# A change to a kernel

A Trainium2 kernel in raw Bass. Each change is traced through the code before it is run; then its result is given, and at the end why.

## The inputs

From the reference program:

~~~python
D_MODEL = 1024
BATCH = 1
SEQ = 256
DEPTH = 2
CTX_LEN = 256
GRID_W = 64
EPS = 1e-6
ROPE_THETA = 10000.0
Q_BLOCK = 128
M_HEADS = 4
M_DH = 96
M_WIDTH = M_HEADS * M_DH
M_CHUNK = 64
M_CONV = 3
A_HEADS = 6
A_KV = 2
A_DH = 64
A_WIDTH = A_HEADS * A_DH
L_HEADS = 4
L_NOPE = 64
L_ROPE = 32
L_QK = L_NOPE + L_ROPE
L_DV = 64
L_QRANK = 256
L_KVRANK = 128
L_WIDTH = L_HEADS * L_DV
MIX_WIDTH = M_WIDTH + A_WIDTH + L_WIDTH
IN_SIZES = (M_WIDTH, M_WIDTH, M_WIDTH, M_WIDTH, 4 * M_HEADS,
            A_WIDTH, A_KV * A_DH, A_KV * A_DH,
            L_QRANK, L_KVRANK, L_ROPE)
IN_WIDTH = sum(IN_SIZES)
D_FF = 3584
N_EXPERTS = 8
TOP_K = 2
F32 = jnp.float32
kernel_name = 'hybrid_mlstm_gqa_mla_prefix_dit'
_drawn_inputs = setup_inputs
def setup_inputs(seed: int = 0) -> dict:
    key = jax.random.key(seed)
    ks = iter(jax.random.split(key, 32))
    def nrm(shape, scale):
        return jax.random.normal(next(ks), shape, F32) * scale
    def gain(shape):
        return 1.0 + nrm(shape, 0.1)
    nd = (DEPTH + 1) // 2
    nm = DEPTH // 2
    d = D_MODEL
    gate_offset = jnp.tile(jnp.repeat(jnp.array([0.0, 3.0], F32), M_HEADS), 2)
    return {
        'x': nrm((BATCH, SEQ, d), 1.0),
        'c': nrm((BATCH, d), 1.0),
        'ctx': nrm((BATCH, CTX_LEN, d), 1.0),
        'c_ctx': nrm((d,), 1.0),
        'mod_w': nrm((DEPTH, d, 6 * d), 0.5 * d ** -0.5),
        'mod_b': nrm((DEPTH, 6 * d), 0.01),
        'norm_mix': gain((DEPTH, d)),
        'norm_ffn': gain((DEPTH, d)),
        'w_in': nrm((DEPTH, d, IN_WIDTH), d ** -0.5),
        'm_conv': nrm((DEPTH, M_CONV, 2 * M_WIDTH), M_CONV ** -0.5),
        'm_gate_b': gate_offset + nrm((DEPTH, 4 * M_HEADS), 0.5),
        'm_norm': gain((DEPTH, M_WIDTH)),
        'a_qnorm': gain((DEPTH, A_DH)),
        'a_knorm': gain((DEPTH, A_DH)),
        'l_cq_norm': gain((DEPTH, L_QRANK)),
        'l_ckv_norm': gain((DEPTH, L_KVRANK)),
        'l_wuq': nrm((DEPTH, L_QRANK, L_HEADS * L_QK), L_QRANK ** -0.5),
        'l_wukv': nrm((DEPTH, L_KVRANK, L_HEADS * (L_NOPE + L_DV)), L_KVRANK ** -0.5),
        'l_qnorm': gain((DEPTH, L_QK)),
        'l_knorm': gain((DEPTH, L_QK)),
        'w_out': nrm((DEPTH, MIX_WIDTH, d), MIX_WIDTH ** -0.5),
        'ffn_wg': nrm((nd, d, D_FF), d ** -0.5),
        'ffn_wu': nrm((nd, d, D_FF), d ** -0.5),
        'ffn_wd': nrm((nd, D_FF, d), D_FF ** -0.5),
        'moe_router': nrm((nm, d, N_EXPERTS), d ** -0.5),
        'moe_wg': nrm((nm, N_EXPERTS, d, D_FF), d ** -0.5),
        'moe_wu': nrm((nm, N_EXPERTS, d, D_FF), d ** -0.5),
        'moe_wd': nrm((nm, N_EXPERTS, D_FF, d), D_FF ** -0.5),
    }
def setup_inputs(seed=0):
    import zlib
    import numpy as np
    out = dict(_drawn_inputs(seed))
    spreads = {}
    factors = {'mod_b': 3.657,
     'm_norm': 2.774,
     'a_qnorm': 8.0,
     'a_knorm': 8.0,
     'l_cq_norm': 8.0,
     'l_ckv_norm': 6.788,
     'l_qnorm': 8.0,
     'l_knorm': 8.0}
    for name, (base, spread) in spreads.items():
        noise = np.random.default_rng([zlib.crc32(name.encode()), seed]).standard_normal(out[name].shape)
        drawn = base * np.exp(spread * noise) if base else spread * noise
        out[name] = jnp.asarray(drawn.astype(out[name].dtype))
    for name, factor in factors.items():
        out[name] = (out[name] * factor).astype(out[name].dtype)
    return out
~~~

## The kernel

This version passes the check below. Parts that the changes do not touch are left out, as marked.

~~~python
from contextlib import ExitStack
import numpy as np
import concourse.bass as bass
from concourse import mybir
F32 = mybir.dt.float32
F32R = mybir.dt.float32r
I32 = mybir.dt.int32
U32 = mybir.dt.uint32
ALU = mybir.AluOpType
ACT = mybir.ActivationFunctionType
AX = mybir.AxisListType
P = 128
NT = 4
TOK = NT * P
D = 1024
KT = D // P
EPS = 1e-6
DEPTH = 2
MH, MD = 4, 96
MW = MH * MD
AH, AKV, AD = 6, 2, 64
LH, NOPE, ROPE = 4, 64, 32
# ... lines 23 to 34 left out
C_TRI, C_ONE, C_IOTA, C_END = 1792, 1920, 2048, 2304
G_M, G_AQ, G_AK, G_LQ, G_LK, G_GB, G_END = 0, 384, 448, 512, 608, 704, 720
W_Q, W_K, W_OG, W_GQA, W_AVCQ, W_CKV, W_MV = (0, 384), (384, 384), (1152, 400), (1552, 512), (2064, 384), (2448, 160), (768, 384)
ROWS_OF_W = (W_AVCQ, W_CKV, W_OG, W_GQA, W_MV)
# ... lines 39 to 67 left out
        self.at = {}
    def add(self, name, bank):
        self.at[name] = (bank, self.count[bank])
# ... lines 71 to 85 left out
def plan_banks():
    plan = BankPlan()
# ... lines 88 to 93 left out
    for L in range(DEPTH):
# ... lines 95 to 124 left out
        for k in range(KT):
            plan.add(("outT", L, k), k % 4)
        for g in gs:
            for half in range(2):
                plan.add(("gateA", L, g, half), 4 + half)
        for half in range(2):
            for t in query_tiles(L):
                plan.add(("out", L, half, t), 4 * half + t)
        for k in range(KT):
            plan.add(("norm", L, "f", k), k % 4)
        if L == 0:
            for j in range(NJ):
                for kind in ("G", "U", "Y0", "Y1"):
                    for t in range(NT):
                        plan.add((kind, j, t), (0 if kind in ("G", "Y0") else 4) + t)
            for g in gs:
                for half in range(2):
                    plan.add(("gateF", L, g, half), 4 + half)
        else:
            for t in range(2):
                plan.add(("router", t), 4 + t)
            plan.add(("pos",), 4)
            for half in range(2):
                plan.add(("gateF", L, 1, half), 6 + half)
    return plan
# ... lines 150 to 172 left out
def build(nc, a, consts, out):
    plan = plan_banks()
# ... lines 175 to 178 left out
    with ExitStack() as ctx:
# ... lines 180 to 182 left out
        def sem(name):
            if name not in sems:
                sems[name] = ctx.enter_context(nc.semaphore(name))
            return sems[name]
# ... lines 187 to 191 left out
        def over(name, under, at, shape):
            return nc.alloc_sbuf_tensor_at(name, shape, F32R, offset=places[under] + 4 * at)
# ... lines 194 to 196 left out
        X = sb("X", [P, NT, D])
        hT = placed_sb("hT", [P, KT * TOK])
        bigA = placed_sb("bigA", [P, NT * D])
        bigB = placed_sb("bigB", [P, 8 * 512])
        cst = sb("cst", [P, C_END])
        gains = sb("gains", [P, DEPTH, G_END])
        scr = placed_sb("scr", [P, 2048])
        crow = sb("crow", [4, 2, 512])
        small = sb("small", [P, 360])
        modT = sb("modT", [P, DEPTH, 6, KT, 2])
        cvec = sb("cvec", [P, KT, 2])
# ... lines 208 to 210 left out
        def view(t, at, *dims):
            n = int(np.prod(dims))
            v = t[:, at:at + n]
# ... lines 214 to 218 left out
        PMO = view(mix, 0, NT, 400)
# ... lines 220 to 229 left out
        PROJ = {W_OG: PMO, W_GQA: PG, W_AVCQ: PAVCQ, W_CKV: PCKV, W_MV: PMV}
        HT = view(hT, 0, KT, TOK)
# ... lines 232 to 239 left out
        XN = view(bigA, 0, NT, D)
        OROW = XN
        QR = view(bigA, 0, NT, LH, LQK)
        KR = view(bigA, 1536, NT, LH, LQK)
        rows_f = view(bigA, 3072, 2, 512)
        rows_b = view(hT, 2560, 2, 512)
        MT = view(bigB, 0, 8, TOK)
        YACC = view(bigA, 0, NT, D)
        GBC_A = view(mix, 0, 2, D)
        TMPX = view(mix, 2048, 2, 512)
        TMPK = view(scr, 0, 2, 512)
        ACC = view(bigB, 0, 2, D)
        XTF = view(bigB, 2048, KT, P)
        YROW = view(bigB, 3072, D)
# ... lines 254 to 256 left out
        GBC_F = view(hT, 0, 2, D)
        SQ = view(scr, 0, NT, 512)
        SIL = view(scr, 0, 2, 512)
        H = view(scr, 1024, 512)
        SILF = view(scr, 0, NT, 512)
        MODROW = view(scr, 0, 2, 512)
        MODB = view(scr, 1024, 2, 512)
        ident = cst[:, C_ID:C_ID + P]
        HH, HL = over("HH", "hT", 0, [P, KT, TOK]), over("HL", "bigB", 0, [P, KT, TOK])
# ... lines 266 to 272 left out
        def tiny(n):
            at_small[0] += n
            assert at_small[0] <= 360
            return small[:, at_small[0] - n:at_small[0]]
        normG = tiny(32).rearrange("p (l w k) -> p l w k", l=2, w=2)
        cqG = tiny(6).rearrange("p (l k) -> p l k", l=2)
# ... lines 279 to 285 stand in the diff
        LG = tiny(16).rearrange("p (t e) -> p t e", t=2)
        RT = tiny(64).rearrange("p (k e) -> p k e", k=8)
        MX, IDXF = tiny(8), tiny(4)
        wts = tiny(4)
        TOT = tiny(8)
        rt = sb("rt", [P, 3, 2, 9])
        SELM, COMB, POS = rt[:, 0], rt[:, 1], rt[:, 2]
        OH = view(scr, 0, 2, 8)
        bank = [ctx.enter_context(nc.psum_tensor(f"bank{b}", [P, 512], F32)) for b in range(8)]
        bank_full = [sem(f"bank_full{b}") for b in range(8)]
# ... lines 296 to 299 left out
        def take_out(eng, name):
            b, n = plan.at[name]
            eng.wait_ge(bank_full[b], n + 1)
            return bank[b], bank_free[b]
        def evacuated(eng, name):
            b, n = plan.at[name]
            eng.wait_ge(bank_free[b], n + 1)
        FFN_STRIDE = 2
        def ffn_at(kind, j, t):
            b, n = plan.at[(kind, 0, t)]
            return b, j * FFN_STRIDE + n
        SC_PER, GA_PRO = 4, 2
        def moe_base(p, b):
            per_pass = NE * MOE_USES[b] + ((GA_PRO + SC_PER) if b == 5 else 0)
            return plan.count[b] + p * per_pass + (GA_PRO if b == 5 else 0)
# ... lines 315 to 337 left out
        for L in range(DEPTH):
            starts["in", L] = len(splits)
            for s, (c0, n) in enumerate((W_Q, W_K) + ROWS_OF_W):
                last = ("conv", L, 4 * s + 3) if s < 2 else ("proj", L, s - 2, NT - 1)
# ... lines 342 to 373 left out
        def is_free(eng, free):
            kind, what = free
            if kind == "product":
                b, n = plan.at[what]
                eng.wait_ge(bank_full[b], n + 1)
            elif kind == "used":
# ... lines 380 to 384 left out
        def moe_src(e, tile):
# ... lines 386 to 390 left out
            else:
                src = w[bass.ds(e * D + 512 * c, 512), FS * j:FS * (j + 1)]
            return src.rearrange("(k p) n -> p k n", p=P)
        def moe_left(eng, p, e, i):
# ... lines 395 to 397 left out
            else:
                b, n = moe_at(p, e, {"g": "G", "u": "U", "d": "Y"}[m], j if m != "d" else c)
                eng.wait_ge(bank_full[b], n + 1)
# ... lines 401 to 433 left out
        def ffn_left(act, j, i):
            if i in (0, 2):
                act.wait_ge(tile_used, j * 2 + (splits[starts["ffn"] + i][2][1]))
            else:
                b, n = ffn_at({1: "G", 3: "U", 4: "Y0", 5: "Y1"}[i], j, NT - 1)
                act.wait_ge(bank_full[b], n + 1)
# ... lines 440 to 456 left out
        def modulated(eng, to, o, L, w, k, g0):
            shift, scale = (0, 1) if w == "a" else (3, 4)
            for g in range(g0, 2):
                cols = slice(256 * g, 256 * (g + 1))
                sc, sh = modT[:, L, scale, k, g:g + 1], modT[:, L, shift, k, g:g + 1]
                if eng is nc.scalar:
                    ins = eng.activation(to[:, cols], o[:, cols], ACT.Identity, scale=sc, bias=sh)
                else:
                    ins = eng.tensor_scalar(to[:, cols], o[:, cols], sc, sh, ALU.mult, ALU.add)
            return ins
        block = ctx.enter_context(nc.Block())
        @block.sync
        def _(sp):
# ... lines 470 to 509 left out
            for t in range(2):
                sp.wait_ge(sem("out_row_ready"), t + 1)
                sp.dma_start(out[0, t * P:(t + 1) * P, :], X[:, 2 + t, :]).then_inc(sem("stored"), 16)
            sp.wait_ge(sem("stored"), 32)
        @block.gpsimd
        def _(pool):
            with nc.allow_non_contiguous_dma("small parameters"):
                pool.dma_start(cst[:, :], consts).then_inc(sem("consts_loaded"), 16)
# ... lines 518 to 523 left out
                for L in range(DEPTH):
                    pool.dma_start(cqG[:, L, 0:2], a["l_cq_norm"][L].rearrange("(k p) -> p k", p=P)).then_inc(sem("params_loaded"), 16)
                    pool.dma_start(cqG[:, L, 2:3], a["l_ckv_norm"][L].rearrange("(k p) -> p k", p=P)).then_inc(sem("params_loaded"), 16)
                    for at, name, n in ((G_M, "m_norm", MW), (G_AQ, "a_qnorm", AD), (G_AK, "a_knorm", AD),
                                        (G_LQ, "l_qnorm", LQK), (G_LK, "l_knorm", LQK), (G_GB, "m_gate_b", 16)):
                        pool.dma_start(gains[:, L, at:at + n], a[name][L].partition_broadcast(P)).then_inc(sem("params_loaded"), 16)
# ... lines 530 to 533 left out
                for L in range(DEPTH):
                    for i in range(12):
                        if L == 0 and i < 2:
                            continue
                        if i < 2:
                            pool.wait_ge(sem("mla_ready0"), 1)
                        else:
# ... lines 541 to 546 stand in the diff
            taken = [0]
            def tile():
                n = taken[0]
                taken[0] += 1
# ... lines 551 to 566 left out
            def product(name):
                b, n = plan.at[name]
                if n:
                    pe.wait_ge(bank_free[b], n)
                return bank[b], bank_full[b]
            def modulation(L, i):
                if i < 12:
                    o, full = product(("mod", L, i))
                    for half in range(2):
                        w = tile()
                        for k in range(4):
                            kk = 4 * half + k
                            mm = pe.matmul(o[0:2, :], cvec[:, kk, :], w[:, k, :], start=kk == 0, stop=kk == KT - 1)
                    mm.then_inc(full, 1)
                if i:
                    evacuated(pe, ("mod", L, i - 1))
# ... lines 583 to 586 left out
            def norm(L, w):
                ts = [t for g in (groups(L) if w == "f" else (0, 1)) for t in (2 * g, 2 * g + 1)]
                pe.wait_ge(sem(f"normed_{L}{w}"), len(ts))
                for k in range(KT):
                    o, full = product(("norm", L, w, k))
# ... lines 592 to 594 left out
            def columns_ready(L, kind, *w):
                evacuated(pe, (kind, L, *w, KT - 2))
                evacuated(pe, (kind, L, *w, KT - 1))
# ... lines 598 to 608 stand in the diff
                                x, y = (w[0][:, k, cols], w[1][:, k, cols]), features(4 * half + k, slice(0, TOK))
                                mm = three(o[0:MD, :], x, y, half + k == 0, half + k == 4)
                            if half:
# ... lines 612 to 614 left out
                for s, (_, n) in enumerate(ROWS_OF_W):
                    rows_product([("proj", L, s, t) for t in range(NT)], range(NT), n)
# ... lines 617 to 669 left out
            def heads(L):
                for g in range(4):
                    evacuated(pe, ("gqaT", L, g))
                for g in range(8):
                    evacuated(pe, ("mlaH", L, g))
                pe.wait_ge(sem(f"qk_ready{L}"), 2)
                def scores(u):
# ... lines 677 to 689 left out
                    for i, (part, mask) in enumerate((("CF", C_MF), ("CB", C_MB))):
                        o, full = product((part, L, u))
                        m0 = mask + (0 if t % 2 else P)
                        pe.matmul(o[:, 0:nk], cst[0:4, C_SEL + h * P:C_SEL + (h + 1) * P], crow[0:4, i, 0:nk],
                                  start=True, stop=False)
                        pe.matmul(o[:, nk - 256:nk], ident, cst[:, m0:m0 + 256], start=False, stop=True).then_inc(full, 1)
                    o, full = product(("S", L, u))
                    pe.matmul(o[:, 0:nk], QK[0:MD, h, rows], QK[0:MD, 4 + h, 0:nk], start=True, stop=True).then_inc(full, 1)
                def turn(u, n):
                    kind, h, t = u
                    src = PA[:, n % 2, :] if kind == "A" else WT
                    if kind == "A":
                        evacuated(pe, ("S", L, u))
# ... lines 703 to 708 left out
                def values(u):
                    kind, h, t = u
                    evacuated(pe, ("T", L, u))
                    o, full = product(("O", L, u))
                    nb = 2 if t < 2 else NT
                    for b in range(nb):
                        if kind == "M":
                            w, v, n = PTM, PMV[:, b, h * MD:(h + 1) * MD], MD
                        elif h < AH:
# ... lines 718 to 745 left out
            def out_project(L):
                pe.wait_ge(sem(f"mix_ready{L}"), 1)
                for k in range(KT):
# ... lines 749 to 754 left out
                for c in range(2):
                    rows_product([("out", L, c, t) for t in query_tiles(L)], query_tiles(L), 512)
            def bank_ready(b, n):
# ... lines 758 to 764 stand in the diff
                        return pair_ap(i % PAIRS, 4, 512)
# ... lines 766 to 771 stand in the diff
                                if not half:
                                    pe.wait_ge(bank_free[b], m)
                                for k in range(4):
                                    mm = three(bank[b][:, :], (w[0][:, k, cols], w[1][:, k, cols]),
                                               features(4 * half + k, slice(0, TOK)), half + k == 0, half + k == 4)
                                if half:
                                    mm.then_inc(bank_full[b], 1)
# ... lines 779 to 796 left out
            def route():
                columns_ready(1, "norm", "f")
                for t in range(2):
                    o, full = product(("router", t))
                    for k in range(KT):
                        mm = pe.matmul(o[:, 0:NE], HT[:, k, (2 + t) * P:(3 + t) * P], RT[:, k, :], start=k == 0, stop=k == KT - 1)
# ... lines 803 to 806 left out
                tri, one = cst[:, C_TRI:C_TRI + P], cst[:, C_ONE:C_ONE + P]
# ... lines 808 to 813 left out
            def experts(p):
# ... lines 815 to 826 left out
                def expert(e):
                    at = [0]
                    def next_tile():
                        i = at[0]
                        at[0] += 1
# ... lines 832 to 848 left out
                    def down(j):
                        b, n = moe_at(p, e, "HT", j)
                        pe.wait_ge(bank_free[b], n + 1)
                        for c in range(2):
# ... lines 853 to 860 left out
                            mm.then_inc(bank_full[b] if j == NJ - 1 else tile_used, 1)
# ... lines 862 to 900 left out
            pe.wait_ge(sem("consts_loaded"), 16)
# ... lines 902 to 904 left out
            for L in range(DEPTH):
                norm(L, "a")
# ... lines 907 to 910 left out
                norm(L, "f")
# ... lines 912 to 919 left out
        def _(act):
            step = sem("act_step")
            steps = [0]
            def then(ins):
                steps[0] += 1
                ins.then_inc(step, 1)
                act.wait_ge(step, steps[0])
# ... lines 927 to 940 stand in the diff
                if w == "a":
                    static_split("ScalarE", first)
                elif L == 0:
                    for i in range(PAIRS):
                        static_split("ScalarE", first + i)
                if (L, w) == (1, "f"):
                    for k in range(0, KT, 2):
# ... lines 948 to 953 stand in the diff
                    o, free = take_out(act, ("norm", L, w, k))
                    modulated(act, TMPK[:, k % 2, :], o, L, w, k, g0).then_inc(free, 1)
                if w == "a":
# ... lines 957 to 959 left out
            act.dma_start(X[:, 0:2, :], a["ctx"][0].rearrange("(t p) d -> p t d", p=P)).then_inc(sem("x_loaded"), 16)
            act.dma_start(X[:, 2:4, :], a["x"][0].rearrange("(t p) d -> p t d", p=P)).then_inc(sem("x_loaded"), 16)
            act.wait_ge(sem("cvec_loaded"), 32)
            act.activation(cvec[:, :, :], cvec[:, :, :], ACT.Silu).then_inc(sem("cvec_ready"), 1)
            def project(L):
                work = {W_CKV: square_latents, W_OG: log_sigmoid, W_GQA: square_gqa}
# ... lines 966 to 971 left out
                for s, w in enumerate(ROWS_OF_W):
                    more = s + 1 < len(ROWS_OF_W)
                    if more:
                        static_split("ScalarE", starts["in", L] + 2 * s + 6)
                    for t in (0, 2):
                        o, free = take_out(act, ("proj", L, s, t))
# ... lines 978 to 987 left out
                    elif w in work:
                        work[w](L)
            def silu_of_convolutions(L):
                for h in (4 + 2, 4 + 3):
                    evacuated(act, ("conv", L, h))
                for c in range(2):
                    act.activation(QK[0:MD, 4 * c:4 * c + 4, :], QK[0:MD, 4 * c:4 * c + 4, :], ACT.Silu).then_inc(sem(f"qk_ready{L}"), 1)
            def square_latents(L):
                for t in range(NT):
                    for w in (W_AVCQ, W_CKV):
                        evacuated(act, ("proj", L, ROWS_OF_W.index(w), t))
                act.activation(SQ[:, :, 0:256], PAVCQ[:, :, 128:384], ACT.Square)
                act.activation(SQ[:, :, 256:416], PCKV[:, :, :], ACT.Square).then_inc(sem(f"latent_squares{L}"), 1)
                sqrt_of(L, "latent", grs[:, 0:12])
            def log_sigmoid(L):
# ... lines 1003 to 1008 stand in the diff
                act.wait_ge(sem(f"latent_rotated{L}"), 1)
                act.activation(SQ[:, :, :], PG[:, :, :], ACT.Square).then_inc(sem(f"gqa_squares{L}"), 1)
                sqrt_of(L, "gqa", grs[:, 16:48])
            def prepare(L):
# ... lines 1013 to 1020 left out
                    act.activation(QR[:, t, :, :], o[:, 0:LH * LQK].rearrange("p (h d) -> p h d", h=LH), ACT.Copy).then_inc(free, 1)
                o, free = take_out(act, ("stab", L))
                act.activation(stab[:, :, :, :], o[:, 0:64].rearrange("p (k t h) -> p k t h", k=4, t=4), ACT.Copy, scale=-1.0)\
# ... lines 1024 to 1029 stand in the diff
                act.activation(SQ[:, :, 0:384].rearrange("p t (h d) -> p t h d", h=LH), QR[:, :, :, :], ACT.Square).then_inc(sem(f"mla_squares{L}"), 1)
                act.wait_ge(sem(f"mla_squares_read{L}"), 1)
                act.activation(SQ[:, :, 0:256].rearrange("p t (h d) -> p t h d", h=LH), KR[:, :, :, 0:64], ACT.Square).then_inc(sem(f"mla_squares{L}"), 1)
                sqrt_of(L, "mla", grs[:, 0:48])
# ... lines 1034 to 1036 left out
            def heads(L):
# ... lines 1038 to 1044 left out
                for u in mixer_units(L):
# ... lines 1046 to 1051 left out
                    if kind == "A":
                        act.wait_ge(sem(f"row_max{L}"), n + 1)
                        o, free = take_out(act, ("S", L, u))
                        act.activation(PA[:, n % 2, 0:nk], o[:, 0:nk], ACT.Exp, bias=nmax[:, 0:1],
                                       accum_out=rsum[:, n % 4:n % 4 + 1]).then_inc(free, 1)
# ... lines 1057 to 1062 left out
                    if before[kind]:
                        turned(before[kind])
                    before[kind] = u
                turned(before["A"])
# ... lines 1067 to 1078 stand in the diff
                for k in range(KT):
                    o, _ = take_out(act, ("outT", L, k))
                    act.activation(HH[:, k, t0 * P:], o[:, t0 * P:], ACT.Copy).then_inc(sem(f"mix_rounded{L}"), 1)
# ... lines 1082 to 1090 left out
            def ffn():
                def step(j, more):
                    for i in range(6):
                        if i == 1:
                            for t in range(NT):
                                b, n = ffn_at("G", j, t)
                                act.wait_ge(bank_full[b], n + 1)
# ... lines 1098 to 1110 left out
            def experts(p):
                def gathered(half, b, n):
                    act.wait_ge(bank_full[b], n + 1)
                    for k in range(4):
                        f = 4 * half + k
                        ins = act.activation(XTF[:, f, :], bank[b][:, k * P:(k + 1) * P], ACT.Identity,
                                             scale=modT[:, 1, 4, f, 1:2], bias=modT[:, 1, 3, f, 1:2])
                    ins.then_inc(bank_free[b], 1)
                def expert(e, more):
                    def turned(j):
                        b, n = moe_at(p, e, "HT", j)
                        act.wait_ge(bank_full[b], n + 1)
                        act.activation(TH[:, 0, :], bank[b][:, :], ACT.Copy).then_inc(sem("expert_rounded"), 1)
                    for i, (m, j, c) in enumerate(tiles):
                        if (m, c) == ("g", 1):
                            b, n = moe_at(p, e, "G", j)
                            act.wait_ge(bank_full[b], n + 1)
# ... lines 1128 to 1132 left out
                        if (m, j, c) == ("d", 2, 1):
                            b, n = moe_at(p, e, "ST")
                            act.wait_ge(bank_full[b], n + 1)
# ... lines 1136 to 1140 left out
                        if (m, j) == ("d", NJ - 1):
                            b, n = moe_at(p, e, "Y", c)
                            act.wait_ge(bank_full[b], n + 1)
# ... lines 1144 to 1156 left out
            for L in range(DEPTH):
                norm(L, "a")
# ... lines 1159 to 1164 left out
                norm(L, "f")
# ... lines 1166 to 1177 left out
        def _(dve):
            step = sem("dve_step")
            steps = [0]
            def then(ins):
                steps[0] += 1
                ins.then_inc(step, 1)
                dve.wait_ge(step, steps[0])
# ... lines 1185 to 1190 left out
            dve.wait_ge(sem("consts_loaded"), 16)
            then(dve.memset(rt[:, :, :, :], 0.0))
            def modulation(L, i):
                if i < 12:
                    if i > 1:
                        b, n = plan.at[("modT", L, i - 2)]
                        dve.wait_ge(bank_full[b], n + 1)
# ... lines 1198 to 1200 left out
                if i:
# ... lines 1202 to 1205 left out
                    if s in (1, 4):
                        g = normG[:, L, s // 4, 4 * half:4 * half + 4].unsqueeze(2).broadcast_to([P, 4, 2])
                        ins = dve.scalar_tensor_tensor(out=dst, in0=src, scalar=1.0, in1=g, op0=ALU.add, op1=ALU.mult)
                    else:
                        ins = dve.tensor_copy(dst, src)
                    ins.then_inc(free, 1)
            def norm(L, w):
                g0 = groups(L)[0] if w == "f" else 0
                dve.wait_ge(sem(f"squares_{L}{w}"), NT - 2 * g0)
                mean(L, f"x{w}", rs[:, 2 * g0:NT], ss[:, 2 * g0:NT], D)
                rstd(L, f"x{w}", rs[:, 2 * g0:NT])
                for t in range(2 * g0, NT):
                    dve.tensor_scalar(XN[:, t, :], X[:, t, :], rs[:, t:t + 1], None, ALU.mult).then_inc(sem(f"normed_{L}{w}"), 1)
# ... lines 1219 to 1221 left out
                elif L == 0:
                    for i in range(PAIRS):
                        static_split(rest, first + i)
                if (L, w) == (1, "f"):
                    for k in range(1, KT, 2):
                        o, free = take_out(dve, ("norm", L, w, k))
                        modulated(dve, HT[:, k, :], o, L, w, k, g0).then_inc(free, 1)
                    return
                for k in range(KT):
                    evacuated(dve, ("norm", L, w, k))
                    then(dve.tensor_copy(HH[:, k, :], TMPK[:, k % 2, :]))
                    dve.tensor_tensor(HL[:, k, :], TMPK[:, k % 2, :], HH[:, k, :].bitcast(F32), ALU.subtract)\
                        .then_inc(sem(f"features_{L}{w}"), 1)
# ... lines 1235 to 1265 left out
            def rope(xs, dim, cos_at, sin_at, heads_n, tmp):
                for i in range(2):
                    x, tm = xs(2 + i), tmp(i)
                    for q in range(2):
# ... lines 1270 to 1272 left out
                        for half in range(2):
                            ins = dve.tensor_tensor(to[:, :, half, :], xo[:, :, half, :],
# ... lines 1275 to 1279 left out
            def gates(L):
# ... lines 1281 to 1286 left out
                for d in range(2):
                    ins = dve.scalar_tensor_tensor(out=g[:, :, d, :], in0=f[:, :, d, :], scalar=-1.0, in1=f[:, :, d, :],
                                                   op0=ALU.mult, op1=ALU.min)
                ins.then_inc(sem(f"gate_negated{L}"), 1)
                dve.wait_ge(sem(f"gate_log{L}"), 1)
                lf = LF[:, :, :].rearrange("p t (d h) -> p t d h", d=2)
                for d in range(2):
                    ins = dve.scalar_tensor_tensor(out=lf[:, :, d, :], in0=f[:, :, d, :], scalar=0.0, in1=g[:, :, d, :],
                                                   op0=ALU.min, op1=ALU.subtract)
                ins.then_inc(sem(f"gates_ready{L}"), 1)
            def norm_gqa(L):
# ... lines 1298 to 1307 left out
                for h0, h1, at in ((0, AH, G_AQ), (AH, 8, G_AK)):
                    for t in range(NT):
                        ins = dve.tensor_tensor(heads_v[:, t, h0:h1, :], heads_v[:, t, h0:h1, :],
# ... lines 1311 to 1316 left out
            def norm_latents(L):
# ... lines 1318 to 1320 left out
                then(dve.tensor_reduce(gss[:, 8:12], SQ[:, :, 384:416], AX.X, ALU.add))
# ... lines 1322 to 1325 left out
                for t in range(NT):
                    evacuated(dve, ("proj", L, ROWS_OF_W.index(W_AVCQ), t))
                    evacuated(dve, ("proj", L, ROWS_OF_W.index(W_CKV), t))
                for x, n, at in ((PAVCQ[:, :, 128:384], 256, 0), (PCKV[:, :, 0:128], 128, 4), (PCKV[:, :, 128:160], 32, 8)):
                    ins = dve.tensor_tensor(x, x, grs[:, at:at + 4].unsqueeze(2).broadcast_to([P, NT, n]), ALU.mult)
                ins.then_inc(sem(f"latent_ready{L}"), 1)
# ... lines 1332 to 1338 left out
            def prepare(L):
                ones = cst[0:4, C_ONE:C_ONE + 1]
                for d, (rows, ki, kf) in enumerate(((rows_f, 0, 1), (rows_b, 2, 3))):
# ... lines 1342 to 1350 left out
                    dve.tensor_copy(rinv[0:4, 0:1], fo[0:4, 0:1]).then_inc(f_free, 1)
                    dve.tensor_tensor(crow[0:4, d, :], io[0:4, :], rows[0:4, 0, :], ALU.subtract).then_inc(i_free, 1)
                    evacuated(dve, ("gateT", L, ki))
# ... lines 1354 to 1367 left out
                dve.tensor_reduce(gss[:, 0:16].rearrange(th, t=NT), sq[:, :, :, 0:64], AX.X, ALU.add)
                dve.tensor_reduce(gss[:, 16:32].rearrange(th, t=NT), sq[:, :, :, 64:96], AX.X, ALU.add)\
# ... lines 1370 to 1372 left out
                then(dve.tensor_reduce(gss[:, 32:48].rearrange(th, t=NT), sk, AX.X, ALU.add))
# ... lines 1374 to 1377 left out
                for t in range(NT):
                    evacuated(dve, ("mlaq", L, t))
                for x, n, at in ((QR[:, :, :, 0:64], 64, 0), (QR[:, :, :, 64:96], 32, 16), (KR[:, :, :, 0:64], 64, 32)):
                    r = grs[:, at:at + 16].rearrange(th, t=NT)
                    for t in range(NT):
                        ins = dve.tensor_tensor(x[:, t], x[:, t], r[:, t, :].unsqueeze(2).broadcast_to([P, LH, n]), ALU.mult)
                then(ins)
                for t in range(NT):
                    dve.tensor_tensor(QR[:, t], QR[:, t], gains[:, L, G_LQ:G_LQ + LQK].unsqueeze(1).broadcast_to([P, LH, LQK]), ALU.mult)
                    ins = dve.tensor_tensor(KR[:, t, :, 0:64], KR[:, t, :, 0:64],
                                            gains[:, L, G_LK:G_LK + 64].unsqueeze(1).broadcast_to([P, LH, 64]), ALU.mult)
                then(ins)
# ... lines 1390 to 1395 left out
            def heads(L):
                dve.wait_ge(sem(f"stab_exp{L}"), 1)
                seen = {"A": [], "M": []}
                def head_out(u, n):
                    kind, h, t = u
                    if kind == "A":
                        o, free = take_out(dve, ("O", L, u))
                        then(dve.reciprocal(rinv[:, 0:1], rsum[:, n % 4:n % 4 + 1]))
                        dve.tensor_scalar(OROW[:, t, MW + 64 * h:MW + 64 * (h + 1)], o[:, 0:64], rinv[:, 0:1], None, ALU.mult)\
# ... lines 1405 to 1408 left out
                for u in mixer_units(L):
# ... lines 1410 to 1412 left out
                    if kind == "A":
                        o, _ = take_out(dve, ("S", L, u))
                        dve.tensor_reduce(nmax[:, 0:1], o[:, 0:nk], AX.X, ALU.max, negate=True).then_inc(sem(f"row_max{L}"), 1)
                    else:
                        o, free = take_out(dve, ("S", L, u))
                        evacuated(dve, ("CF", L, u))
                        dve.tensor_tensor_reduce(EF[:, 0:nk], EF[:, 0:nk], o[:, 0:nk], MD ** -0.5, 0.0, ALU.mult, ALU.add, den[:, 0:1])
                        evacuated(dve, ("CB", L, u))
                        dve.tensor_tensor_reduce(EB[:, 0:nk], EB[:, 0:nk], o[:, 0:nk], MD ** -0.5, 0.0, ALU.mult, ALU.add, den[:, 1:2])\
                            .then_inc(free, 1)
                        evacuated(dve, ("S", L, u))
# ... lines 1424 to 1427 left out
                        if d:
                            b, n = plan.at[("T", L, d[-1])]
                            dve.wait_ge(bank_full[b], n + 1)
# ... lines 1431 to 1440 left out
            def out_project(L):
                t0 = query_tiles(L)[0]
                nt = NT - t0
                dve.wait_ge(sem(f"mlstm_squares{L}"), 1)
                then(dve.tensor_reduce(gss[:, 0:4 * nt].rearrange("p (t h) -> p t h", h=MH),
                                       SQ[:, t0:NT, 0:MW].rearrange("p t (h d) -> p t h d", h=MH), AX.X, ALU.add))
                mean(L, "mlstm", grs[:, 0:4 * nt], gss[:, 0:4 * nt], MD)
                rstd(L, "mlstm", grs[:, 0:4 * nt])
                x = OROW[:, t0:NT, 0:MW]
                for t in range(nt):
                    v = OROW[:, t0 + t, 0:MW].rearrange("p (h d) -> p h d", h=MH)
                    ins = dve.tensor_tensor(v, v, grs[:, 4 * t:4 * t + 4].unsqueeze(2).broadcast_to([P, MH, MD]), ALU.mult)
                then(ins)
                then(dve.tensor_tensor(x, x, gains[:, L, G_M:G_M + MW].unsqueeze(1).broadcast_to([P, nt, MW]), ALU.mult))
                dve.wait_ge(sem(f"out_gate{L}"), 1)
                dve.tensor_tensor(x, x, PMO[:, t0:NT, 0:MW], ALU.mult).then_inc(sem(f"mix_ready{L}"), 1)
                first = starts["out", L]
                static_split(rest, first)
                for k in range(KT):
                    o, free = take_out(dve, ("outT", L, k))
                    dve.wait_ge(sem(f"mix_rounded{L}"), k + 1)
                    dve.tensor_tensor(HL[:, k, t0 * P:], o[:, t0 * P:], HH[:, k, t0 * P:].bitcast(F32), ALU.subtract).then_inc(free, 1)
                static_split(rest, first + 1)
                static_split(rest, first + 2)
                for g in groups(L):
                    for half in range(2):
                        evacuated(dve, ("gateA", L, g, half))
                for c in range(2):
                    cols = slice(512 * c, 512 * (c + 1))
                    if c == 0:
                        static_split(rest, first + 3)
                    for t in query_tiles(L):
                        o, free = take_out(dve, ("out", L, c, t))
# ... lines 1474 to 1484 stand in the diff
                            def rest_of_hidden(f):
                                dve.wait_ge(sem("hidden_rounded"), j * 4 + (f + 1))
                                dve.tensor_tensor(TL[:, f, :], SILF[:, f, :], TH[:, f, :].bitcast(F32), ALU.subtract)\
                                    .then_inc(sem("hidden_ready"), 1)
                            for f in range(4):
# ... lines 1490 to 1492 left out
                                dve.wait_ge(bank_full[b], n + 1)
# ... lines 1494 to 1497 left out
                        if i > 3:
                            c = i - 4
                            for t in range(NT):
                                b, n = ffn_at(f"Y{c}", j, t)
                                dve.wait_ge(bank_full[b], n + 1)
                                y = YACC[:, t, 512 * c:512 * (c + 1)]
# ... lines 1504 to 1509 left out
                for half in range(2):
                    for g in range(2):
                        evacuated(dve, ("gateF", 0, g, half))
# ... lines 1513 to 1520 stand in the diff
                    dve.tensor_copy(LG[:, t, :], o[:, 0:NE]).then_inc(free, 1)
                iota = cst[:, C_IOTA:C_IOTA + NE]
                for t in range(2):
                    evacuated(dve, ("router", t))
# ... lines 1525 to 1533 left out
                for t in range(2):
                    for c in range(2):
                        ins = dve.tensor_scalar(OH[:, c, :], iota, IDXF[:, 2 * t + c:2 * t + c + 1], None, ALU.is_equal)
                    then(ins)
# ... lines 1538 to 1541 left out
                dve.tensor_copy(TOT[:, 0:1], wts[:, 0:1]).then_inc(sem("routed"), 1)
                o, free = take_out(dve, ("pos",))
                dve.tensor_copy(POS[:, :, 0:NE], o[:, 0:2 * NE].rearrange("p (t e) -> p t e", t=2))
                then(dve.tensor_reduce(TOT[:, 1:2], o[:, 2 * NE:3 * NE], AX.X, ALU.max))
# ... lines 1546 to 1552 stand in the diff
                        ins = dve.tensor_scalar(dst[:, t, :], cst[:, C_IOTA + p * P:C_IOTA + (p + 1) * P],
                                                POS[:, t, bass.ds(e, 1)], weight[:, t, bass.ds(e, 1)], ALU.is_equal, ALU.mult)
                    return ins
                def tokens(half, b, n):
# ... lines 1557 to 1563 left out
                def scattered(i, b, n):
                    t, c = i // 2, i % 2
                    dve.wait_ge(bank_full[b], n + 1)
                    y = ACC[:, t, 512 * c:512 * (c + 1)]
# ... lines 1568 to 1577 left out
                def expert(e, more):
# ... lines 1579 to 1582 left out
                    for i, (m, j, c) in enumerate(tiles):
# ... lines 1584 to 1588 left out
                        if (m, c) == ("u", 1):
# ... lines 1590 to 1592 left out
                            dve.wait_ge(bank_full[b], n + 1)
# ... lines 1594 to 1614 left out
            def finish():
                for half in range(2):
                    evacuated(dve, ("gateF", 1, 1, half))
                for t in range(2):
                    then(dve.tensor_tensor(ACC[:, t, :], ACC[:, t, :], GBC_F[:, 1, :], ALU.mult))
                    dve.tensor_tensor(X[:, 2 + t, :], X[:, 2 + t, :], ACC[:, t, :], ALU.add).then_inc(sem("out_row_ready"), 1)
# ... lines 1621 to 1627 left out
            for L in range(DEPTH):
                norm(L, "a")
# ... lines 1630 to 1633 left out
                norm(L, "f")
# ... lines 1635 to 1646 left out
def kernel(**inputs):
# ... lines 1648 to 1658 left out
    out = nc.dram_tensor("out", (1, 256, D), F32, kind="ExternalOutput").ap()
# ... lines 1660 to 1662 left out
~~~

## The check

Each version is built for the chip and then run in the instruction-level simulator with its race detector on. The run must end, and the outputs must be finite and agree with the reference within bounds. A version can fail by a data race, a semaphore race, a deadlock, NaN or inf, wrong values, a read of memory that it has not written, or a refusal by the build. The simulator fills memory that was never written with NaN and refuses most reads of bytes that still belong to an earlier tile. The race detector takes semaphore waits and drains, with what follows from them, as order. Queue order serves between TensorE's matmuls and transposes, except in the row-tile case below; on another engine it does not order a compute instruction's write after an earlier compute instruction's read, whatever the distance. It also counts as data races, when nothing orders them, two engines on one PSUM bank and 32-partition quadrant, reads included; two matmuls from different row tiles of one tiling mode into one bank and quadrant; and two Pool instructions in which different Q7 cores both read or both write the same 16 partitions, the cores being counted from each operand's start partition. A wait on an engine's compute instruction covers its earlier compute instructions. Most reads of SBUF or PSUM bytes last written under another tensor's name are refused, padding included.

## Change 1, to the kernel above

~~~diff
--- before.py
+++ after.py
@@ -279,7 +279,7 @@
         ss, rs = tiny(8), tiny(4)
         gss = tiny(48)
         grs = tiny(48)
-        nmax, rsum, rinv = tiny(1), tiny(4), tiny(1)
+        nmax, rsum, rinv, warm = tiny(1), tiny(4), tiny(1), tiny(1)
         den = tiny(2)
         dabs = tiny(2)
         stab = tiny(64).rearrange("p (k t h) -> p k t h", k=4, t=4)
@@ -541,6 +541,12 @@
                             evacuated(pool, ("mod", L, i - 2))
                         pool.dma_start(MODB[0:2, i % 2, :], a["mod_b"][L, 512 * i:512 * (i + 1)].partition_broadcast(2))\
                             .then_inc(sem(f"modb_loaded{i % 2}"), 16)
+                for k in range(KT):
+                    b, n = plan.at["norm", 0, "f", k]
+                    pool.wait_ge(bank_full[b], n + 1)
+                pool.memset(YACC[:, :, :], 0.0).then_inc(sem("sums_cleared"), 1)
+                pool.wait_ge(sem("x_updated_1f"), 1)
+                pool.memset(ACC[:, :, :], 0.0).then_inc(sem("sums_cleared"), 1)
         PARAMS = 16 * (DEPTH * (2 + 6 + 8) + 1)
         @block.tensor
         def _(pe):
@@ -598,11 +604,12 @@
             def features(k, cols):
                 return HH[:, k, cols], HL[:, k, cols]
             def project(L):
-                pe.wait_ge(sem(f"features_{L}a"), KT)
                 for c in range(2):
                     banks = [product(("conv", L, 4 * c + h)) for h in range(4)]
                     for half in range(2):
                         w = split_tile()
+                        if c == 0:
+                            pe.wait_ge(sem(f"features_{L}a"), 4 * half + 4)
                         for h, (o, full) in enumerate(banks):
                             for k in range(4):
                                 cols = slice(h * MD, (h + 1) * MD)
@@ -758,7 +765,6 @@
                 pe.wait_ge(bank_free[b], n)
                 return bank[b], bank_full[b]
             def ffn():
-                pe.wait_ge(sem("features_0f"), KT)
                 def step(j):
                     def split_of(i):
                         pe.wait_ge(split_lo, j * 6 + (starts["ffn"] + i + 1))
@@ -766,6 +772,8 @@
                     for n, kind in enumerate(("G", "U")):
                         for half in range(2):
                             w = split_of(2 * n + half)
+                            if n == 0:
+                                pe.wait_ge(sem("features_0f"), 4 * half + 4)
                             for f in range(4):
                                 b, m = ffn_at(kind, j, f)
                                 cols = slice(f * P, (f + 1) * P)
@@ -927,14 +935,23 @@
             def sqrt_of(L, name, v):
                 act.wait_ge(sem(f"{name}_mean{L}"), 1)
                 act.activation(v, v, ACT.Sqrt).then_inc(sem(f"{name}_root{L}"), 1)
+            def sqrt_ahead():
+                act.activation(warm[:, :], cst[:, C_ONE:C_ONE + 1], ACT.Sqrt)
             def norm(L, w):
                 g0 = groups(L)[0] if w == "f" else 0
                 if L == 0 and w == "a":
+                    act.wait_ge(sem("consts_loaded"), 16)
                     act.wait_ge(sem("x_loaded"), 32)
-                else:
-                    act.wait_ge(sem(f"x_updated_{L}{w}"), 1)
+                sqrt_ahead()
                 for t in range(2 * g0, NT):
-                    act.activation(bigB[:, t * D:(t + 1) * D], X[:, t, :], ACT.Square, accum_out=ss[:, t:t + 1]).then_inc(sem(f"squares_{L}{w}"), 1)
+                    if (L, w) != (0, "a"):
+                        act.wait_ge(sem(f"x_updated_{L}{w}"), t - 2 * g0 + 1)
+                    junk = bigB[:, t * D:(t + 1) * D]
+                    if w == "f":
+                        junk = scr[:, t % 2 * D:(t % 2 + 1) * D]
+                        if t - 2 * g0 > 1:
+                            act.wait_ge(sem(f"squares_{L}f"), t - 2 * g0 - 1)
+                    act.activation(junk, X[:, t, :], ACT.Square, accum_out=ss[:, t:t + 1]).then_inc(sem(f"squares_{L}{w}"), 1)
                 sqrt_of(L, f"x{w}", rs[:, 2 * g0:NT])
                 evacuated(act, ("modT", L, 11))
                 first = starts["in", L] if w == "a" else starts["ffn"]
@@ -948,6 +965,7 @@
                         o, free = take_out(act, ("norm", L, w, k))
                         modulated(act, HT[:, k, :], o, L, w, k, g0).then_inc(free, 1)
                     return
+                act.wait_ge(sem(f"squares_{L}{w}"), NT - 2 * g0)
                 for k in range(KT):
                     if k > 1:
                         act.wait_ge(sem(f"features_{L}{w}"), k - 1)
@@ -1003,6 +1021,9 @@
                 act.wait_ge(sem(f"gate_negated{L}"), 1)
                 then(act.activation(gtmp[:, :, :], gtmp[:, :, :], ACT.Exp))
                 act.activation(gtmp[:, :, :], gtmp[:, :, :], ACT.Ln, bias=1.0).then_inc(sem(f"gate_log{L}"), 1)
+                for t in range(NT):
+                    evacuated(act, ("proj", L, ROWS_OF_W.index(W_OG), t))
+                act.activation(PMO[:, :, 0:MW], PMO[:, :, 0:MW], ACT.Sigmoid).then_inc(sem(f"out_gate{L}"), 1)
             def square_gqa(L):
                 for t in range(NT):
                     evacuated(act, ("proj", L, ROWS_OF_W.index(W_GQA), t))
@@ -1024,6 +1045,7 @@
                     .then_inc(free, 1)
                 evacuated(act, ("stab", L))
                 act.activation(stab[:, 2:4, :, :], stab[:, 2:4, :, :], ACT.Exp).then_inc(sem(f"stab_exp{L}"), 1)
+                sqrt_ahead()
                 for t in range(NT):
                     evacuated(act, ("mlaq", L, t))
                     evacuated(act, ("mlakv", L, t))
@@ -1067,12 +1089,12 @@
                 turned(before["M"])
             def out_project(L):
                 t0 = query_tiles(L)[0]
+                sqrt_ahead()
                 last = [u for u in mixer_units(L) if u[0] == "M"][-1]
                 evacuated(act, ("O", L, last))
                 evacuated(act, ("modT", 1, 11))
                 act.activation(SQ[:, t0:NT, 0:MW], OROW[:, t0:NT, 0:MW], ACT.Square).then_inc(sem(f"mlstm_squares{L}"), 1)
                 sqrt_of(L, "mlstm", grs[:, 0:4 * (NT - t0)])
-                act.activation(PMO[:, t0:NT, 0:MW], PMO[:, t0:NT, 0:MW], ACT.Sigmoid).then_inc(sem(f"out_gate{L}"), 1)
                 first = starts["out", L]
                 act.wait_ge(sem(f"mix_ready{L}"), 1)
                 static_split("ScalarE", first)
@@ -1474,11 +1496,14 @@
                         dve.tensor_tensor(TMPX[:, t % 2, :], o[:, :], GBC_A[:, t // 2, cols], ALU.mult).then_inc(free, 1)
                         evacuated(dve, ("out", L, c, t))
                         ins = dve.tensor_tensor(X[:, t, cols], X[:, t, cols], TMPX[:, t % 2, :], ALU.add)
-                        if t % 2:
-                            then(ins) if (c, t) != (1, NT - 1) else None
-                ins.then_inc(sem(f"x_updated_{L}f"), 1)
+                        if c:
+                            ins.then_inc(sem(f"x_updated_{L}f"), 1)
+                            if t % 2 and t < NT - 1:
+                                dve.wait_ge(sem(f"x_updated_{L}f"), t - t0 + 1)
+                        elif t % 2:
+                            then(ins)
             def ffn():
-                then(dve.memset(YACC[:, :, :], 0.0))
+                dve.wait_ge(sem("sums_cleared"), 1)
                 def step(j, more):
                     for i in range(6):
                         if i == 3:
@@ -1513,8 +1538,7 @@
                 evacuated(dve, ("Y1", NJ - 1, NT - 1))
                 for t in range(NT):
                     then(dve.tensor_tensor(YACC[:, t, :], YACC[:, t, :], GBC_F[:, t // 2, :], ALU.mult))
-                    ins = dve.tensor_tensor(X[:, t, :], X[:, t, :], YACC[:, t, :], ALU.add)
-                ins.then_inc(sem("x_updated_1a"), 1)
+                    dve.tensor_tensor(X[:, t, :], X[:, t, :], YACC[:, t, :], ALU.add).then_inc(sem("x_updated_1a"), 1)
             def route():
                 for t in range(2):
                     o, free = take_out(dve, ("router", t))
@@ -1546,7 +1570,7 @@
                 then(dve.tensor_copy(TOT[:, 2:3], o[:, 0:1]))
                 dve.tensor_copy(TOT[:, 3:4], o[:, 0:1]).then_inc(free, 1)
                 dve.tensor_scalar(flag[:, :], TOT[:, 1:2], P + 0.5, None, ALU.is_gt).then_inc(sem("flag_ready"), 1)
-                then(dve.memset(ACC[:, :, :], 0.0))
+                dve.wait_ge(sem("sums_cleared"), 2)
             def experts(p):
                 def one_hot(dst, e, weight):
                     for t in range(2):
~~~

### Trace

1. The hunks in order.
- `small`: adds `warm = tiny(1)`.
- Pool: two memsets, `YACC` (bigA 0..4095) after eight `bank_full` waits, and `ACC` (bigB 0..2047) after `x_updated_1f` reaches 1. Each increments `sums_cleared`.
- PE `project` and `ffn`: one wait for 8 features becomes waits for 4 and for 8, one per half.
- ACT `norm`: `sqrt_ahead`, a `consts_loaded` wait, per-tile `x_updated` waits, junk squares in `scr` for "f", and a `squares` wait before `TMPK`.
- `log_sigmoid`: the Sigmoid on `PMO` moves here from `out_project`. `prepare` and `out_project` gain `sqrt_ahead`.
- DVE `out_project` and `ffn`: `x_updated` counts once per tile. The `YACC` and `ACC` memsets become waits on `sums_cleared`.

2. Space and operands of `warm`. The printed `tiny` calls sum to 32+6+8+4+48+48+6+2+2+64+16+64+8+4+4+8 = 324, so 325 fits in 360 as far as printed. The activation reads `cst[:, C_ONE:C_ONE + 1]`, loaded by the `consts` DMA, and ACT now waits `consts_loaded` 16 first. Nothing printed reads `warm`. Do its repeated writes overlap? Between two calls ACT waits on results that follow its own later instructions: `features_0a` after the first, `mix_ready` between the `out_project` call and that of norm "f". The writes are ordered.

3. First Pool memset. `YACC` shares bigA with `XN`, `OROW`, `QR` and `KR`. The last layer-0 users are the DVE `XN` writes and the PE transposes that read them. PE waits `normed_0f` for 4 tiles, then fills ("norm",0,"f",k) in banks k%4. Pool waits `n + 1` for all eight k, so every transpose has finished, the DVE writes before them too. DVE then waits `sums_cleared` ≥ 1 before any `YACC` accumulation. The view is of bigA, the same name that later reads use. GpSimd writes SBUF only, so the operand is legal.
Could Pool be stuck? Its earlier loop ends with layer-1 modulation, and ACT's layer-0 `out_project` already waits for ("modT", 1, 11). No cycle arises.

4. Second Pool memset. `ACC` is bigB 0..2047, where `HL` also lies: `HL[:, k, :]` is at 512k, so `ACC` covers k = 0..3. In layer 1 `query_tiles` is 2, 3, and `x_updated_1f` becomes 1 after the c = 1 add of t = 2. Question: may PE still be reading `HL` for ("out",1,1,3)?
The body of `rows_product` is left out. The printed facts: four splits, `first` to `first + 3`, serve two column halves, hence one per (c, half of four k); the tiles' banks are distinct (6 and 7 for c = 1); `project` and `ffn` both run half outermost, banks within, k innermost.
With that shape the c = 1 order is half 0 for t = 2, 3 (k 0..3), then half 1 for t = 2, 3 (k 4..7). The bank for t = 2 is signalled in half 1, after both half-0 products. TensorE matmuls complete in program order, as the Trainium skill states on its TensorE page. When Pool sees 1, only t = 3 with k = 4..7 can remain, at bigB 2048..4095. That is disjoint from `ACC` to the element. The suspicion closes on that loop shape; with the tile outermost it would be a race.

5. Other users of bigB 0..2047 in that window. The old norm squares wrote `bigB[:, t * D:...]`, for t = 2, 3 the upper half; the new "f" norm writes `scr`. `XTF` starts at 2048 and `YROW` at 3072. The normalised features go to `HT` in hT. DVE uses `ACC` only after `sums_cleared` ≥ 2. The second increment cannot come before `x_updated_1f`, long after DVE's wait for 1, so no wait is met by the wrong increment.
The removed `then` also ordered earlier DVE work. `POS` and `TOT[:, 2:3]` are already covered by earlier `then`s, and `flag` has `flag_ready`. No printed later reader loses its order.

6. Split feature waits. In `project`, c = 0, half 0 reads k 0..3 after 4 increments and half 1 reads k 4..7 after 8. DVE increments `features` on the `HL` write of k, after `then` on `HH`, so count 4 means k 0..3 are complete. For c = 1 both counts are already met. `ffn` has the same form for G; U follows in PE order. PE takes the split before waiting for features, but ACT performs its first `static_split` before its norm evacuation, and DVE's features do not need this later PE work. No cycle shows.

7. Squares in `scr`. For layer 0, "f", t = 0..3 uses halves 0, 1, 0, 1. At t = 2 ACT waits `squares_0f` ≥ 1, at t = 3 ≥ 2: each half's previous write is finished. Before `TMPK` (scr 0..1023) ACT waits 4. For layer 1, t = 2, 3 use different halves and the return path does not write `TMPK`; `OH` by DVE follows its own wait on both squares. Earlier contents: `SQ` was read by the DVE reduce ahead of `x_updated`, and `MODB`/`MODROW` ended before ("modT", 1, 11). With "f" out of bigB, squares may start while PE reads `HL` for later tiles.

8. Per-tile `x_updated`. Layer 0, c = 1: increments at t = 0, 1, 2, 3; at t = 1 DVE waits 2, so `TMPX[0]` and `TMPX[1]` are free before t = 2. For c = 0 `then` runs at t = 1 and 3. Layer 1: c = 0 has `then` at t = 3, and c = 1 needs none. ACT waits 1..4 or 1..2, matching the increments. `x_updated_1a` gets four, one per `X` add; the junk for norm "a" in bigB begins after ("Y1", NJ - 1, NT - 1), when the last products with `HL` are done. DVE rewrites bigA as `XN` only after four squares, hence after the last `YACC` read.

9. Sigmoid. `PMO[:, :, 0:MW]` needs all four W_OG evacuations, and the added waits on ("proj", L, index, t) supply them, own and DVE writes alike. Gate columns 384..399 are not touched. Is there a deadlock with DVE? ACT has passed `gate_negated` by then; whether the DVE evacuations precede `gates` is in left-out lines, but `gates` needs the W_OG rows of every tile. `out_gate` is incremented once per layer before DVE's product. For layer 1 two extra tiles get a sigmoid that nobody reads.

10. Weighing. No printed line gives a certain fault. The riskiest access is `pool.memset(ACC[:, :, :], 0.0)` after a count of 1 while t = 3 is unfinished. The half-outermost order and `HL` k 4..7 starting at column 2048 close it, with some doubt since `rows_product` is unseen; if wrong, the failure would be a data race. The forecast is a pass.

Verdict before the run: it passes the check (chance of passing: 77 in 100).

### Result

The version passed the check.

## Why change 1 passed

A near version failed with a data race:

~~~text
RaceCondition: Single-core race (core 0)
WRITE(bigB) without proper synchronization with prior op READ(HL_50) which is PE instruction #1783, but this WRITE is only synchronized with PE instructions through #1780.
Prior Instruction I-3571 :  PE Matmult out=[dt.float32@bank7_set:[[512, 128], [1, 512]]] in=[dt.float32r@WBH_55_set:[[2048, 128], [1, 512]], dt.float32r@HL_50_set+2432:[[4096, 128], [1, 128]]] start_tensor_calc=False stop_tensor_calc=False tile_size=(128, 128) tile_position=(0, 0) 
[cut]
~~~

From that version to this one:

~~~diff
--- before.py
+++ after.py
@@ -947,5 +947,10 @@
                     if (L, w) != (0, "a"):
                         act.wait_ge(sem(f"x_updated_{L}{w}"), t - 2 * g0 + 1)
-                    act.activation(bigB[:, t * D:(t + 1) * D], X[:, t, :], ACT.Square, accum_out=ss[:, t:t + 1]).then_inc(sem(f"squares_{L}{w}"), 1)
+                    junk = bigB[:, t * D:(t + 1) * D]
+                    if w == "f":
+                        junk = scr[:, t % 2 * D:(t % 2 + 1) * D]
+                        if t - 2 * g0 > 1:
+                            act.wait_ge(sem(f"squares_{L}f"), t - 2 * g0 - 1)
+                    act.activation(junk, X[:, t, :], ACT.Square, accum_out=ss[:, t:t + 1]).then_inc(sem(f"squares_{L}{w}"), 1)
                 sqrt_of(L, f"x{w}", rs[:, 2 * g0:NT])
                 evacuated(act, ("modT", L, 11))
@@ -961,4 +966,5 @@
                         modulated(act, HT[:, k, :], o, L, w, k, g0).then_inc(free, 1)
                     return
+                act.wait_ge(sem(f"squares_{L}{w}"), NT - 2 * g0)
                 for k in range(KT):
                     if k > 1:
~~~

The fragile place is norm "f" squaring tile t as soon as `x_updated` reaches its count, while TensorE still makes the last `out` products.

The near version wrote that scrap to `bigB[:, t * D:(t + 1) * D]`, and `HL` lies over bigB. The message names a read at `HL_50_set+2432` into bank 7. As 2432 = 4·512 + 384, this is k = 4, columns of t = 3, and bank 7 = 4·1 + 3 is ("out", L, 1, 3). Scrap for t = 2 covers bigB 2048..3071, so it holds those elements; t = 2's wait covers PE only up to t = 2's product, in line with "only synchronized with PE instructions through #1780". The message does not name the writer; the repair takes only norm "f"'s squares out of bigB, and of those only t = 2's covers these elements, in either layer.

The rule, from the check's text and the message: a write needs order from semaphore waits or drains after every earlier read of its bytes by another engine. This version writes `junk = scr[:, t % 2 * D:(t % 2 + 1) * D]`, which no `out` product reads. Reusing a half is ordered by `act.wait_ge(sem(f"squares_{L}f"), t - 2 * g0 - 1)`, and `TMPK`, also in scr, by `act.wait_ge(sem(f"squares_{L}{w}"), NT - 2 * g0)`. The kernel before the change kept bigB safe because one `x_updated` increment came after all tiles.

On a chip. No chip run of this version is shown, and a pass in the simulator leaves that open.

The trace in hindsight. The forecast was right. Step 7 decided it: squares moved to `scr` may start while TensorE reads `HL` for later tiles.

Step 4 rested on the left-out body of `rows_product`. The near message supports its reading: #1783 reads k = 4 for t = 3 with `start_tensor_calc=False`, just past the last ordered instruction #1780. The pass settles for the simulator that clearing `ACC`, bigB 0..2047, is ordered there. Step 9 left the DVE order of evacuations and `gates` to unprinted lines; the completed run settles that no deadlock follows.

To carry over. When one wait for all tiles becomes a wait per tile, check that scratch written after the early wait does not overlie operands that matmuls for later tiles still read.
